# A change to a kernel

A Trainium2 kernel in raw Bass for eight cores. Each change is traced through the code before it is run; then its result is given, and at the end why.

## The inputs

From the reference program:

~~~python
D_MODEL = 1024
BATCH = 8
SEQ = 2048
DEPTH = 1
PLE_DIM = 256
POOL_WIDTH = D_MODEL // 2
POOL_GROUPS = 4
POOL_GROUP_DIM = POOL_WIDTH // POOL_GROUPS
POOL_WINDOWS = (2, 4, 8, 16)
SB_HEAD_DIM = 64
SB_HEADS = (D_MODEL // 2) // SB_HEAD_DIM
SB_WIDTH = SB_HEADS * SB_HEAD_DIM
Q_BLOCK = 128
N_BRANCHES = 2
OFF_Q = POOL_WIDTH
OFF_K = OFF_Q + SB_WIDTH
OFF_V = OFF_K + SB_WIDTH
OFF_GATE = OFF_V + SB_WIDTH
IN_WIDTH = OFF_GATE + N_BRANCHES * D_MODEL
N_GROUPS = 4
EXPERTS_PER_GROUP = 8
TOP_K_IN_GROUP = 2
D_EXPERT = D_MODEL // 2
LN_EPS = 1e-5
DEEPNORM_ALPHA = (2.0 * DEPTH) ** 0.25
DEEPNORM_BETA = (8.0 * DEPTH) ** -0.25
def setup_inputs(seed: int = 0) -> dict:
    key = jax.random.key(seed)
    ks = jax.random.split(key, 24)
    L, D = DEPTH, D_MODEL
    def nrm(k, shape, scale):
        return jax.random.normal(k, shape, jnp.float32) * scale
    col_scale = jnp.concatenate([
        jnp.ones((POOL_WIDTH + 2 * SB_WIDTH,), jnp.float32),
        jnp.full((SB_WIDTH,), DEEPNORM_BETA, jnp.float32),
        jnp.ones((N_BRANCHES * D,), jnp.float32)])
    return {
        "x": nrm(ks[0], (BATCH, SEQ, D), 1.0),
        "p": nrm(ks[1], (DEPTH, BATCH, SEQ, PLE_DIM), 1.0),
        "w_in": nrm(ks[2], (L, D, IN_WIDTH), D ** -0.5) * col_scale,
        "w_pool": nrm(ks[3], (L, POOL_GROUPS, POOL_GROUP_DIM, POOL_GROUP_DIM), POOL_GROUP_DIM ** -0.5),
        "pool_scale": 1.0 + nrm(ks[4], (L, POOL_WIDTH), 0.1),
        "w_pu": nrm(ks[5], (L, POOL_WIDTH, D), DEEPNORM_BETA * POOL_WIDTH ** -0.5),
        "w_au": nrm(ks[6], (L, SB_WIDTH, D), DEEPNORM_BETA * SB_WIDTH ** -0.5),
        "w_o": nrm(ks[7], (L, D, D), DEEPNORM_BETA * D ** -0.5),
        "ln1_g": 1.0 + nrm(ks[8], (L, D), 0.02),
        "ln1_b": nrm(ks[9], (L, D), 0.02),
        "w_rg": nrm(ks[10], (L, D, N_GROUPS), D ** -0.5),
        "b_rg": nrm(ks[11], (L, N_GROUPS), 0.01),
        "w_re": nrm(ks[12], (L, N_GROUPS, D, EXPERTS_PER_GROUP), D ** -0.5),
        "b_re": nrm(ks[13], (L, N_GROUPS, EXPERTS_PER_GROUP), 0.01),
        "w_eg": nrm(ks[14], (L, N_GROUPS, EXPERTS_PER_GROUP, D, D_EXPERT), DEEPNORM_BETA * D ** -0.5),
        "w_eu": nrm(ks[15], (L, N_GROUPS, EXPERTS_PER_GROUP, D, D_EXPERT), DEEPNORM_BETA * D ** -0.5),
        "w_ed": nrm(ks[16], (L, N_GROUPS, EXPERTS_PER_GROUP, D_EXPERT, D), DEEPNORM_BETA * D_EXPERT ** -0.5),
        "w_pg": nrm(ks[17], (L, D, D), D ** -0.5),
        "w_pp": nrm(ks[18], (L, PLE_DIM, D), DEEPNORM_BETA * PLE_DIM ** -0.5),
        "ln2_g": 1.0 + nrm(ks[19], (L, D), 0.02),
        "ln2_b": nrm(ks[20], (L, D), 0.02),
    }
~~~

## The kernel

This version passes the check below. Parts that the changes do not touch are left out, as marked.

~~~python
import numpy as np
from contextlib import ExitStack
import concourse.bass as bass
import concourse.mybir as mybir
from concourse.bass_utils import run_bass_kernel_spmd
F32 = mybir.dt.float32
BF16 = mybir.dt.bfloat16
AF = mybir.ActivationFunctionType
ALU = mybir.AluOpType
AX = mybir.AxisListType
S = 2048
D = 1024
NT = S // 128
ALPHA = 2.0 ** 0.25
EPS = 1e-5
# ... lines 16 to 27 stand in the diff
T_K = T_ONE + 32
T_E = T_K + 32
# ... lines 30 to 36 stand in the diff
        return nc.dram_tensor(name, list(shape), F32, kind="ExternalInput").ap()
    x_d = din("x", [S, D])
    pT_d = din("pT", [256, S])
    win_d = din("w_in", [D, 4096])
# ... lines 41 to 49 left out
    weg_d = din("w_eg", [NEXP * 128, 4096])
    weu_d = din("w_eu", [NEXP * 128, 4096])
    wed_d = din("w_ed", [NEXP * 128, 4096])
# ... lines 53 to 59 left out
    xs_dram = nc.dram_tensor("xsorted", [NROW, D], BF16).ap()
    ys_dram = nc.dram_tensor("ysorted", [NROW, D], F32).ap()
    acc_dram = nc.dram_tensor("accum", [S, D], F32).ap()
    out_d = nc.dram_tensor("out", [S, D], F32, kind="ExternalOutput").ap()
    with ExitStack() as es:
        arena = es.enter_context(nc.sbuf_tensor("arena", [128, ARENA_KB * 256], F32))
        ps = es.enter_context(nc.psum_tensor("ps", [128, 4096], F32))
        def sem(name):
            return es.enter_context(nc.semaphore(name))
        def R(kb, nkb, dt=F32):
            a = arena[:, int(kb * 256):int((kb + nkb) * 256)]
            return a if dt == F32 else a.bitcast(dt)
        def bank(b, n=1):
            return ps[:, b * 512:(b + n) * 512]
        def k3(ap, k):
            return ap.rearrange("p (k n) -> p k n", k=k)
        ident = R(0, 0.5)
# ... lines 77 to 81 left out
        g_bc = R(3, 4)
        b_bc = R(7, 4)
# ... lines 84 to 86 left out
        XT = k3(R(14, 32, BF16), 8)
# ... lines 88 to 90 left out
        QT = k3(R(78, 16, BF16), 4)
# ... lines 92 to 108 left out
        tabs = R(12.25, 0.75)[:, 0:NTAB]
        idbf = R(13, 0.25, BF16)
        zt = R(176, 2, BF16)
        MG = k3(R(78, 32, BF16), 8)
# ... lines 113 to 121 left out
        xr = [R(46, 4), R(50, 4)]
        rbufs = [R(54, 4), R(58, 4)]
# ... lines 124 to 131 stand in the diff
        sgb = [R(202, 2), R(204, 2)]
        RA, RB = R(46, 2), R(48, 2)
# ... lines 134 to 157 stand in the diff
        d_xs = [sem("d_xs0"), sem("d_xs1")]
# ... lines 159 to 200 left out
        s_y = sem("s_y")
# ... lines 202 to 215 left out
        s_pg = sem("s_pg")
        s_pp = sem("s_pp")
        s_sgb = sem("s_sgb")
        s_tb = sem("s_tb")
        s_acc = sem("s_acc")
# ... lines 221 to 225 left out
        s_idx = sem("s_idx")
        s_zt = sem("s_zt")
        d_z = sem("d_z")
        d_sc = sem("d_sc")
# ... lines 230 to 237 stand in the diff
        s_g = sem("s_g")
        s_u = sem("s_u")
        s_sg = sem("s_sg")
        s_h = sem("s_h")
        s_dn = sem("s_dn")
        s_ya = sem("s_ya")
# ... lines 244 to 261 stand in the diff
        for n in range(80):
# ... lines 263 to 275 left out
        UN = [(h, hf, kb) for h in range(8) for hf in range(2) for kb in range(8 * hf + 7, -1, -1)]
# ... lines 277 to 279 left out
        FIRST = [kb == 8 * hf + 7 for (h, hf, kb) in UN]
# ... lines 281 to 283 left out
        nFILL = [sum(FILL[:u]) for u in range(NU + 1)]
# ... lines 285 to 290 stand in the diff
            sp.dma_start(out=ident, in_=ident_d).then_inc(d_ident, 16)
            sp.dma_start(out=cstf, in_=cst_d).then_inc(d_cst, 16)
            sp.dma_start(out=pscale, in_=pscale_d).then_inc(d_misc, 16)
            sp.dma_start(out=g_bc, in_=ln1g_d.partition_broadcast(128)).then_inc(d_misc, 16)
            sp.dma_start(out=b_bc, in_=ln1b_d.partition_broadcast(128)).then_inc(d_misc, 16)
# ... lines 296 to 308 left out
            sp.wait_ge(s_wbf, 2)
# ... lines 310 to 323 stand in the diff
            for i in range(NT + 2):
# ... lines 325 to 328 left out
                if i >= 2:
                    t = i - 2
                    sp.wait_ge(s_acc, 2 * t + 2)
                    sp.dma_start(out=acc_dram[t * 128:(t + 1) * 128, :], in_=x1bs[t % 3]).then_inc(d_acc[t % 3], 16)
# ... lines 333 to 367 stand in the diff
            for i in range(NT):
# ... lines 369 to 373 left out
                for k in range(8):
                    ins = pe.transpose(out=ps[:, b * 1024 + k * 128: b * 1024 + (k + 1) * 128], in_=xs[b][:, k * 128:(k + 1) * 128], identity=ident)
                ins.then_inc(s_xtp, 1)
# ... lines 377 to 381 left out
            def proj(n, w, m, tc):
                free_bank(n)
                for k in range(8):
                    ins = pe.matmul(bank(n % 8), lhsT=w[:, k, m * 128:(m + 1) * 128], rhs=XT[:, k, tc * 512:(tc + 1) * 512], start=(k == 0), stop=(k == 7))
# ... lines 386 to 494 left out
            def heads(i):
# ... lines 496 to 504 left out
                for k in range(8):
                    ins = pe.matmul(ps[:, 2048:2084], lhsT=x1Tfs[b][:, k, :], rhs=wr_sb[:, k, :], start=(k == 0), stop=(k == 7))
                ins.then_inc(s_lg, 1)
                for hh in (1, 0):
                    if hh == 0:
                        pe.wait_ge(s_log, i + 1)
                    for k in range(8):
                        ins = pe.matmul(bank(4 + hh), lhsT=XTt[b][:, k, :], rhs=wpg_bf[:, k, hh * 512:(hh + 1) * 512], start=(k == 0), stop=(k == 7))
# ... lines 513 to 515 left out
                    for k in range(2):
                        ins = pe.matmul(bank(6 + hh), lhsT=pT[:, k, i * 128:(i + 1) * 128], rhs=wpp_bf[:, k, hh * 512:(hh + 1) * 512], start=(k == 0), stop=(k == 1))
                    ins.then_inc(s_pp, 1)
# ... lines 519 to 525 left out
            pe.wait_ge(s_mask, 1)
# ... lines 527 to 582 stand in the diff
                act.wait_ge(s_xtp, i + 1)
                act.copy(out=XT[:, 0:4, i * 128:(i + 1) * 128], in_=k3(bank(2 * (i % 2)), 4)).then_inc(s_xta, 1)
# ... lines 585 to 625 left out
            def weights(u):
# ... lines 627 to 631 left out
                act.activation(out=Ab[zb][:, c0:], in_=PBp[:, c0:], func=AF.Exp, scale=-1.0).then_inc(s_a, 1)
            for it in range(NU + 1):
                if it < NU:
                    soft(it)
                if it >= 1:
                    weights(it - 1)
            act.wait_ge(d_z, 16 * NZ)
            for it in range(len(GATES)):
                pb = (it % 2) * 4
                act.wait_ge(s_gp, it + 1)
                if it >= 2:
# ... lines 643 to 645 left out
            for it in range(NT + 2):
                if 1 <= it <= NT:
                    i = it - 1
                    act.wait_ge(s_x1, i + 1)
                    act.copy(out=X1B[:, i, :], in_=x1bs[i % 3]).then_inc(s_xb, 1)
                if it < NT:
                    i = it
                    st = STT[:, i, :]
# ... lines 654 to 664 left out
                if 1 <= it <= NT:
                    i = it - 1
                    act.wait_ge(s_t1, i + 1)
                    if i >= 2:
                        act.wait_ge(s_pg, 2 * (i - 1))
                    act.copy(out=XTt[i % 2][:, 0:4, :], in_=k3(bank(2), 4)).then_inc(s_ta, 1)
                    act.wait_ge(s_td, 2 * i + 1)
                    act.copy(out=XTt[i % 2][:, 4:8, :], in_=k3(bank(3), 4)).then_inc(s_ta, 1)
            act.wait_ge(s_ex, 1)
# ... lines 674 to 711 stand in the diff
                dve.wait_ge(s_xtp, i + 1)
# ... lines 713 to 789 left out
            def scale_and_bias(st, i, rstd, nb):
                v, t, y, q = st[:, 4:5], st[:, 5:6], st[:, 6:7], st[:, 7:8]
                n = 9 * i
                def then(ins):
                    nonlocal n
                    n += 1
                    ins.then_inc(rstd, 1)
                    dve.wait_ge(rstd, n)
                then(dve.tensor_scalar(out=v, in0=st[:, 1:2], scalar1=EPS, scalar2=None, op0=ALU.add))
                then(dve.tensor_scalar(out=t.bitcast(I32), in0=v.bitcast(I32), scalar1=1, scalar2=None, op0=ALU.logical_shift_right))
                then(dve.tensor_scalar(out=y.bitcast(I32), in0=t.bitcast(I32), scalar1=-1.0, scalar2=float(0x5f3759df), op0=ALU.mult, op1=ALU.add))
                for c in (3.0, 12.0, 768.0):
                    then(dve.scalar_tensor_tensor(out=q, in0=y, scalar=y, in1=v, op0=ALU.mult, op1=ALU.mult))
                    then(dve.scalar_tensor_tensor(out=y, in0=q, scalar=c, in1=y, op0=ALU.subtract, op1=ALU.mult))
                dve.scalar_tensor_tensor(out=st[:, 3:4], in0=st[:, 0:1], scalar=2.0 ** -13, in1=y, op0=ALU.mult, op1=ALU.mult)
                dve.tensor_scalar(out=st[:, 2:3], in0=y, scalar1=-2.0 ** -13, scalar2=None, op0=ALU.mult).then_inc(nb, 1)
# ... lines 806 to 849 left out
            def chain(ins):
                ins.then_inc(s_q, 1)
                nq[0] += 1
                dve.wait_ge(s_q, nq[0])
# ... lines 854 to 906 left out
            ov, ovi, df = RS[:, 0:32], RS[:, 704:736], RS[:, 736:768]
# ... lines 908 to 910 left out
            cmp_ = RA[:, 0:32 * NTHR].rearrange("p (e j) -> p e j", j=NTHR)
            chain(dve.tensor_tensor(out=cmp_, in0=cnt.unsqueeze(2).to_broadcast([128, 32, NTHR]), in1=tabrow(12, NTHR, 32), op=ALU.is_gt))
# ... lines 913 to 921 stand in the diff
            chain(dve.tensor_tensor(out=four(RA), in0=four(RB), in1=gm4, op=ALU.mult))
            chain(dve.tensor_tensor(out=four(RD), in0=four(RA), in1=by_group(mk1), op=ALU.mult))
            chain(dve.reduce_sum(out=gm, in_=RD.rearrange("p (t e) -> p t e", t=T), axis=AX.X))
            chain(dve.tensor_tensor(out=four(RE_), in0=four(RA), in1=by_group(mk2), op=ALU.mult))
            chain(dve.reduce_sum(out=m1, in_=RE_.rearrange("p (t e) -> p t e", t=T), axis=AX.X))
            chain(dve.tensor_copy(out=idx1, in_=gm))
            chain(dve.tensor_copy(out=idx2, in_=m1))
            dve.tensor_copy(out=RS[:, 0:1], in_=RS[:, 0:1]).then_inc(s_idx, 1)
            half = (NOV + 1) // 2
            for a in range(0, NOV, half):
                n = min(half, NOV - a)
                c3 = RA[:, 0:n * 32].rearrange("p (j e) -> p j e", e=32)
# ... lines 934 to 989 stand in the diff
            pool.tensor_copy(out=cbf_flat, in_=cstf[:, 0:384]).then_inc(s_cbf, 1)
            pool.wait_ge(d_ident, 16)
            pool.tensor_copy(out=idbf, in_=ident).then_inc(s_cbf, 1)
# ... lines 993 to 1063 left out
            for it in range(len(GATES)):
                pair, cc, tc = GATES[it]
                tb = etmp[it % 2]
                pool.wait_ge(s_gm, 2 * it + 2)
                pool.tensor_tensor(out=MG[:, pair * 4 + cc, tc * 512:(tc + 1) * 512], in0=tb[2], in1=tb[3], op=ALU.add).then_inc(s_mg, 1)
# ... lines 1069 to 1092 stand in the diff
                pool.tensor_tensor(out=x1bs[i % 3], in0=x1bs[i % 3], in1=g_bc, op=ALU.mult).then_inc(s_x1g, 1)
# ... lines 1094 to 1136 stand in the diff
    triU = (j[:, None] >= j[None, :]).astype(np.float32)
    ones = np.ones((128, 128), np.float32)
    mask01 = (j[:, None] < j[None, :]).astype(np.float32)
    rcs = np.zeros((4, 16), np.float32)
# ... lines 1141 to 1143 left out
    return np.ascontiguousarray(np.concatenate([triU, ones, mask01, rcs], axis=1).astype(np.float32))
# ... lines 1145 to 1175 left out
~~~

## The check

Each version is built for the chip and then run in the instruction-level simulator with its race detector on. The run must end, and the outputs must be finite and agree with the reference within bounds. A version can fail by a data race, a semaphore race, a deadlock, NaN or inf, wrong values, a read of memory that it has not written, or a refusal by the build. The simulator fills memory that was never written with NaN and refuses most reads of bytes that still belong to an earlier tile. The race detector takes semaphore waits and drains, with what follows from them, as order. Queue order serves between TensorE's matmuls and transposes, except in the row-tile case below; on another engine it does not order a compute instruction's write after an earlier compute instruction's read, whatever the distance. It also counts as data races, when nothing orders them, two engines on one PSUM bank and 32-partition quadrant, reads included; two matmuls from different row tiles of one tiling mode into one bank and quadrant; and two Pool instructions in which different Q7 cores both read or both write the same 16 partitions, the cores being counted from each operand's start partition. A wait on an engine's compute instruction covers its earlier compute instructions. Most reads of SBUF or PSUM bytes last written under another tensor's name are refused, padding included.

## Change 1, to the kernel above

~~~diff
--- before.py
+++ after.py
@@ -16,12 +16,14 @@
 NEXP = 32
 WIN = (2, 4, 8, 16)
 ARENA_KB = 207
-CAP = 192
-HC = CAP // 2
-NOV = 2 * S // (CAP + 1)
-NTILE = NEXP + NOV
-NROW = NTILE * CAP
-NTHR = (S - CAP + CAP - 1) // CAP
+CB = 144
+HB = CB // 2
+CO = 128
+NTHR = -(-(S - CB) // CO)
+NOV = max(min(n * NTHR, (2 * S - n * (CB - CO + 1)) // CO) for n in range(1, NEXP + 1))
+NROW = NEXP * CB + NOV * CO
+NSEQ = NEXP + NOV
+assert NOV == NEXP - 1
 U32 = mybir.dt.uint32
 I32 = mybir.dt.int32
 T_ONE = 12 + NTHR
@@ -30,7 +32,10 @@
 T_J = T_E + 32
 T_P = T_J + NOV
 NTAB = T_P + 1
-NZ = NROW * D // 128 // 4096 + -(-(NROW * D // 128 % 4096) // 512)
+ZCOL = NROW * D // 128
+ZCUT = [(a, min(4096, ZCOL - a)) for a in range(0, ZCOL, 4096)]
+assert ZCOL % 1024 == 0
+NZ = len(ZCUT) + -(-2 * NOV // 8)
 def build():
     nc = bass.Bass("TRN2", target_bir_lowering=False)
     def din(name, shape):
@@ -124,8 +129,8 @@
         x1bs = [R(62 + 4 * j, 4) for j in range(3)]
         LOG = k3(R(74, 2.25), NT)
         wr_sb = k3(R(76.5, 1.125), 8)
-        tb2 = [R(134, 2), R(136, 2)]
-        bnst = [R(138, 0.0625)[:, 0:12], R(138.0625, 0.0625)[:, 0:12]]
+        tb2 = [R(186, 2), R(188, 2)]
+        bnst = [R(13.25, 0.0625)[:, 0:12], R(13.3125, 0.0625)[:, 0:12]]
         STT = k3(R(206, 0.5), NT)
         x1Tfs = [k3(R(190, 4), 8), k3(R(194, 4), 8)]
         XTt = [k3(R(198, 2, BF16), 8), k3(R(200, 2, BF16), 8)]
@@ -134,24 +139,29 @@
         MA, MB, MC = R(52, 1, BF16), R(53, 1, BF16), R(54, 1, BF16)
         RD, RE_ = R(55, 2), R(57, 2)
         RS = R(59, 3)
-        w1g, w2g = R(202, 0.0625), R(202.0625, 0.0625)
-        idx1, idx2 = R(202.125, 0.0625, U32), R(202.1875, 0.0625, U32)
-        widx = R(202.25, 0.25, U32)
-        wg_s = [k3(R(110 + 24 * j, 8, BF16), 8) for j in range(3)]
-        wu_s = [k3(R(118 + 24 * j, 8, BF16), 8) for j in range(3)]
-        wd_s = [k3(R(126 + 24 * j, 8, BF16), 4) for j in range(3)]
-        xt = [k3(R(62 + 4 * j, 4, BF16)[0:HC, :], 2) for j in range(3)]
-        XTs = [k3(R(190 + 3 * j, 3, BF16), 8) for j in range(2)]
-        hT = [k3(R(196 + 1.5 * j, 1.5, BF16), 4) for j in range(2)]
-        sgx = [R(199 + 1.5 * j, 1.5) for j in range(2)]
-        ysb = [k3(R(78 + 8 * j, 8)[0:HC, :], 2) for j in range(2)]
-        xtp = [ps[:, j * 512:(j + 1) * 512].bitcast(BF16)[:, 0:4 * CAP].rearrange("p (k n) -> p k n", k=4) for j in range(2)]
-        accb = [R(14 + 4 * j, 4) for j in range(3)]
-        ya = [R(26 + 4 * j, 4) for j in range(3)]
-        yb = [R(38, 4), R(42, 4), R(46, 4)]
-        ob = [R(50, 4), R(54, 4)]
-        bnst2 = [R(58, 0.0625)[:, 0:12], R(58.0625, 0.0625)[:, 0:12]]
-        STT2 = k3(R(59, 0.5), NT)
+        w1g, w2g = R(206.5, 0.0625), R(206.5625, 0.0625)
+        idx1, idx2 = R(206.625, 0.0625, U32), R(206.6875, 0.0625, U32)
+        widx, oidx = R(206.75, 0.125, U32), R(206.875, 0.125, U32)
+        def expert_slot(kb):
+            return k3(R(kb, 8, BF16), 8), k3(R(kb + 8, 8, BF16), 8), k3(R(kb + 16, 8, BF16), 4)
+        w_b = [expert_slot(110 + 24 * j) for j in range(3)]
+        w_o = [expert_slot(78), expert_slot(14)]
+        xt_b = [k3(R(46 + 4 * j, 4, BF16)[0:HB, :], 2) for j in range(3)]
+        xt_o = [R(58, 2, BF16), R(60, 2, BF16)]
+        XTs = [k3(R(62, 2.25, BF16), 8), k3(R(65, 2, BF16), 8)]
+        hT = [k3(R(68, 1.125, BF16), 4), k3(R(69.5, 1, BF16), 4)]
+        sgx = [[R(71 + 1.125 * d2, kb) for d2 in range(2)] for kb in (1.125, 1)]
+        y_b = [k3(R(182 + 8 * j, 8)[0:HB, :], 2) for j in range(2)]
+        y_o = [R(198 + 4 * j, 4) for j in range(2)]
+        dg = [[R((38 if i < 8 else 102) + i % 8 + 0.5 * q, 0.5) for q in range(2)] for i in range(NT)]
+        def xtp(rows):
+            return [ps[:, j * 512:(j + 1) * 512].bitcast(BF16)[:, 0:4 * rows].rearrange("p (k n) -> p k n", k=4) for j in range(2)]
+        accb = [R(158 + 4 * i, 4) if i < 6 else R(110 + 4 * (i - 6), 4) for i in range(NT)]
+        ya = [R(14 + 4 * j, 4) for j in range(6)]
+        yb = [R(78 + 4 * j, 4) for j in range(6)]
+        ob = [R(46 + 4 * j, 4) for j in range(4)]
+        bnst2 = [R(13.25, 0.0625)[:, 0:12], R(13.3125, 0.0625)[:, 0:12]]
+        STT2 = k3(R(62, 0.5), NT)
         d_ident = sem("d_ident")
         d_cst = sem("d_cst")
         d_misc = sem("d_misc")
@@ -230,8 +240,14 @@
         d_wg = [sem("d_wg%d" % j) for j in range(3)]
         d_wu = [sem("d_wu%d" % j) for j in range(3)]
         d_wd = [sem("d_wd%d" % j) for j in range(3)]
-        d_x = [sem("d_x%d" % j) for j in range(3)]
-        d_y = [sem("d_y0"), sem("d_y1")]
+        d_xb = [sem("d_xb%d" % j) for j in range(3)]
+        d_xo = [sem("d_xo%d" % j) for j in range(2)]
+        d_og = [sem("d_og%d" % j) for j in range(2)]
+        d_ou = [sem("d_ou%d" % j) for j in range(2)]
+        d_od = [sem("d_od%d" % j) for j in range(2)]
+        d_yb = [sem("d_yb%d" % j) for j in range(2)]
+        d_yo = [sem("d_yo%d" % j) for j in range(2)]
+        s_dg = sem("s_dg")
         s_tr = sem("s_tr")
         s_xta2 = sem("s_xta2")
         s_xtd2 = sem("s_xtd2")
@@ -244,18 +260,18 @@
         s_yd = sem("s_yd")
         d_ln2 = sem("d_ln2")
         d_al = [sem("d_al%d" % j) for j in range(3)]
-        d_ga = [sem("d_ga%d" % j) for j in range(3)]
-        d_gb = [sem("d_gb%d" % j) for j in range(3)]
-        n_a = sem("n_a")
-        n_u = sem("n_u")
+        d_ga = [sem("d_ga%d" % j) for j in range(6)]
+        d_gb = [sem("d_gb%d" % j) for j in range(6)]
+        n_sum = sem("n_sum")
         n_bn = sem("n_bn")
         n_mv = sem("n_mv")
+        n_sd = sem("n_sd")
         n_rstd = sem("n_rstd")
         n_nb = sem("n_nb")
         n_nrm = sem("n_nrm")
         n_g = sem("n_g")
         n_b = sem("n_b")
-        d_out = [sem("d_out0"), sem("d_out1")]
+        d_out = [sem("d_out%d" % j) for j in range(4)]
         block = es.enter_context(nc.Block())
         EV = []
         ca = cd = turn = 0
@@ -285,6 +301,14 @@
         nADD = [sum(kb > 0 for (h, hf, kb) in UN[:u]) for u in range(NU + 1)]
         def pieces(c0):
             return [(c0, 512), (512, 1024)] if c0 < 512 else [(c0, 1024)]
+        def base(s):
+            return s % 2 == 0
+        def rows_of(s):
+            return CB if base(s) else CO
+        def chunks_of(s):
+            return [(0, HB), (HB, CB)] if base(s) else [(0, CO)]
+        nY = [s // 2 * 3 + s % 2 * 2 for s in range(NSEQ + 1)]
+        nDN = [2 * n for n in nY]
         GATES = [(pair, cc, tc) for pair in range(2) for cc in range(4) for tc in range(4)]
         @block.sync
         def _(sp):
@@ -310,14 +334,12 @@
             win_block(wst[1], 3).then_inc(d_wst[1], 16)
             sp.wait_ge(s_zt, 1)
             zrows = xs_dram.rearrange("r d -> (r d)").rearrange("(p n) -> p n", p=128)
-            ncol = NROW * D // 128
-            for a in range(0, ncol, 4096):
-                w = min(4096, ncol - a) // 1024 if (min(4096, ncol - a) % 1024 == 0) else 0
-                if w:
-                    sp.dma_start(out=zrows[:, a:a + 1024 * w].rearrange("p (r n) -> p r n", r=w), in_=zt[:, 0:1024].unsqueeze(1).to_broadcast([128, w, 1024])).then_inc(d_z, 16)
-                else:
-                    for a2 in range(a, ncol, 512):
-                        sp.dma_start(out=zrows[:, a2:a2 + 512], in_=zt[:, 0:512]).then_inc(d_z, 16)
+            for (a, w) in ZCUT:
+                sp.dma_start(out=zrows[:, a:a + w].rearrange("p (r n) -> p r n", n=1024), in_=zt[:, 0:1024].unsqueeze(1).to_broadcast([128, w // 1024, 1024])).then_inc(d_z, 16)
+            orows = ys_dram[NEXP * CB:NROW, :].rearrange("(p r) (h n) -> p (r h) n", p=128, h=2)
+            for a in range(0, 2 * NOV, 8):
+                w = min(8, 2 * NOV - a)
+                sp.dma_start(out=orows[:, a:a + w, :], in_=zt.bitcast(F32).unsqueeze(1).to_broadcast([128, w, 512])).then_inc(d_z, 16)
             sp.dma_start(out=tabs, in_=tab_d).then_inc(d_tab, 16)
             sp.wait_ge(s_gp, len(GATES))
             sp.dma_start(out=wr_sb, in_=wr_d.rearrange("(k p) n -> p k n", p=128)).then_inc(d_wr, 16)
@@ -333,35 +355,31 @@
             sp.wait_ge(s_x1, NT)
             sp.dma_start(out=g_bc, in_=ln2g_d.partition_broadcast(128)).then_inc(d_ln2, 16)
             sp.dma_start(out=b_bc, in_=ln2b_d.partition_broadcast(128)).then_inc(d_ln2, 16)
-            def load_rows(j):
-                if j >= 3:
-                    sp.wait_ge(s_tr, j - 2)
-                sp.dma_start(out=xt[j % 3], in_=xs_dram[j * CAP:(j + 1) * CAP, :].rearrange("(p q) n -> p q n", q=2)).then_inc(d_x[j % 3], 16)
+            def load_rows(e):
+                sp.dma_start(out=xt_b[e % 3], in_=xs_dram[e * CB:(e + 1) * CB, :].rearrange("(p q) n -> p q n", q=2)).then_inc(d_xb[e % 3], 16)
+            sp.wait_ge(s_idx, 2)
             sp.wait_ge(d_sc, 16 * 2 * NT)
             for t in range(3):
                 sp.wait_ge(d_acc[t], 16 * ((NT - t + 2) // 3))
-            load_rows(0)
-            load_rows(1)
-            for i in range(3):
-                sp.dma_start(out=accb[i], in_=acc_dram[i * 128:(i + 1) * 128, :]).then_inc(d_al[i], 16)
-            for j in range(NTILE):
-                if j + 2 < NTILE:
-                    load_rows(j + 2)
-                sp.wait_ge(s_ya, 2 * j + 2)
-                sp.wait_ge(s_yd, 2 * j + 2)
-                sp.dma_start(out=ys_dram[j * CAP:(j + 1) * CAP, :].rearrange("(p q) n -> p q n", q=2), in_=ysb[j % 2]).then_inc(d_y[j % 2], 16)
+            for e in range(3):
+                load_rows(e)
+            for e in range(NEXP):
+                if e + 3 < NEXP:
+                    sp.wait_ge(s_tr, 2 * e + 1)
+                    load_rows(e + 3)
+                sp.wait_ge(s_ya, nY[2 * e + 1])
+                sp.wait_ge(s_yd, nY[2 * e + 1])
+                sp.dma_start(out=ys_dram[e * CB:(e + 1) * CB, :].rearrange("(p q) n -> p q n", q=2), in_=y_b[e % 2]).then_inc(d_yb[e % 2], 16)
+                if e >= NEXP - 3:
+                    g = e - (NEXP - 3)
+                    sp.wait_ge(s_dn, nDN[2 * e + 1])
+                    for i in range(6 * g, min(6 * g + 6, NT)):
+                        sp.dma_start(out=accb[i], in_=acc_dram[i * 128:(i + 1) * 128, :]).then_inc(d_al[g], 16)
             for i in range(NT):
-                if i >= 3:
-                    sp.wait_ge(n_a, i - 2)
-                    sp.dma_start(out=accb[i % 3], in_=acc_dram[i * 128:(i + 1) * 128, :]).then_inc(d_al[i % 3], 16)
-                if i >= 2:
-                    sp.wait_ge(n_b, i - 1)
-                    sp.dma_start(out=out_d[(i - 2) * 128:(i - 1) * 128, :], in_=ob[i % 2]).then_inc(d_out[i % 2], 16)
-            for i in range(NT - 2, NT):
                 sp.wait_ge(n_b, i + 1)
-                sp.dma_start(out=out_d[i * 128:(i + 1) * 128, :], in_=ob[i % 2]).then_inc(d_out[i % 2], 16)
-            sp.wait_ge(d_out[0], 16 * (NT // 2))
-            sp.wait_ge(d_out[1], 16 * (NT // 2))
+                sp.dma_start(out=out_d[i * 128:(i + 1) * 128, :], in_=ob[i % 4]).then_inc(d_out[i % 4], 16)
+            for j in range(4):
+                sp.wait_ge(d_out[j], 16 * (NT // 4))
         @block.tensor
         def _(pe):
             pe.wait_ge(d_ident, 16)
@@ -527,56 +545,89 @@
             pe.matmul(bank(0), lhsT=mask01, rhs=MA, start=True, stop=False)
             pe.matmul(bank(0)[:, 32:512], lhsT=ones_bf, rhs=MB[:, 0:480], start=False, stop=True)
             pe.matmul(bank(1)[:, 0:32], lhsT=ones_bf, rhs=MB[:, 480:512], start=True, stop=True).then_inc(s_rank, 1)
-            def rows_T(j):
-                pe.wait_ge(d_x[j % 3], 16 * (j // 3 + 1))
-                if j >= 1:
-                    pe.wait_ge(s_xta2, j)
-                    pe.wait_ge(s_xtd2, j)
+            def rows_T(s):
+                n = s // 2
+                if base(s):
+                    pe.wait_ge(d_xb[n % 3], 16 * (n // 3 + 1))
+                else:
+                    pe.wait_ge(d_xo[n % 2], 16 * (n // 2 + 1))
+                if s >= 1:
+                    pe.wait_ge(s_xta2, s)
+                    pe.wait_ge(s_xtd2, s)
+                tp = xtp(rows_of(s))
                 for k in range(8):
-                    for q in range(2):
-                        ins = pe.transpose(out=xtp[k // 4][:, k % 4, q * HC:(q + 1) * HC], in_=xt[j % 3][:, q, k * 128:(k + 1) * 128], identity=idbf[0:HC, 0:HC])
+                    for q, (a, b) in enumerate(chunks_of(s)):
+                        rows = xt_b[n % 3][:, q, :] if base(s) else xt_o[n % 2]
+                        ins = pe.transpose(out=tp[k // 4][:, k % 4, a:b], in_=rows[:, k * 128:(k + 1) * 128], identity=idbf[0:b - a, 0:b - a])
                 ins.then_inc(s_tr, 1)
-            def gate_up(j):
-                b, s3 = j % 2, j % 3
-                pe.wait_ge(s_xta2, j + 1)
-                pe.wait_ge(s_xtd2, j + 1)
+            def gate_up(s):
+                n, rows = s // 2, rows_of(s)
+                pe.wait_ge(s_xta2, s + 1)
+                pe.wait_ge(s_xtd2, s + 1)
+                wg, wu, wd = w_b[n % 3] if base(s) else w_o[n % 2]
                 for d2 in range(2):
-                    n = 2 * j + d2
-                    pe.wait_ge(d_wg[s3], 16 * (j // 3 + 1))
-                    if n >= 2:
-                        pe.wait_ge(s_sg, n - 1)
+                    if base(s):
+                        pe.wait_ge(d_wg[n % 3], 16 * (n // 3 + 1))
+                    else:
+                        pe.wait_ge(d_og[n % 2], 16 * (n // 2 + 1))
+                    if s >= 1:
+                        pe.wait_ge(s_sg, 2 * s + d2 - 1)
                     for c in range(2):
                         for k in range(8):
-                            ins = pe.matmul(bank(2 + d2)[:, c * CAP:(c + 1) * CAP], lhsT=wg_s[s3][:, k, (2 * d2 + c) * 128:(2 * d2 + c + 1) * 128], rhs=XTs[b][:, k, :], start=(k == 0), stop=(k == 7))
+                            ins = pe.matmul(bank(2 + d2)[:, c * rows:(c + 1) * rows], lhsT=wg[:, k, (2 * d2 + c) * 128:(2 * d2 + c + 1) * 128], rhs=XTs[s % 2][:, k, :], start=(k == 0), stop=(k == 7))
                     ins.then_inc(s_g, 1)
-                    pe.wait_ge(d_wu[s3], 16 * (j // 3 + 1))
-                    if n >= 2:
-                        pe.wait_ge(s_h, n - 1)
+                    if base(s):
+                        pe.wait_ge(d_wu[n % 3], 16 * (n // 3 + 1))
+                    else:
+                        pe.wait_ge(d_ou[n % 2], 16 * (n // 2 + 1))
+                    if s >= 1:
+                        pe.wait_ge(s_h, 2 * s + d2 - 1)
                     for c in range(2):
                         for k in range(8):
-                            ins = pe.matmul(bank(4 + d2)[:, c * CAP:(c + 1) * CAP], lhsT=wu_s[s3][:, k, (2 * d2 + c) * 128:(2 * d2 + c + 1) * 128], rhs=XTs[b][:, k, :], start=(k == 0), stop=(k == 7))
+                            ins = pe.matmul(bank(4 + d2)[:, c * rows:(c + 1) * rows], lhsT=wu[:, k, (2 * d2 + c) * 128:(2 * d2 + c + 1) * 128], rhs=XTs[s % 2][:, k, :], start=(k == 0), stop=(k == 7))
                     ins.then_inc(s_u, 1)
-            def down(j):
-                b, s3 = j % 2, j % 3
-                pe.wait_ge(s_h, 2 * j + 2)
-                pe.wait_ge(d_wd[s3], 16 * (j // 3 + 1))
-                for m in range(2):
-                    n = 2 * j + m
+            def down(s):
+                n = s // 2
+                pe.wait_ge(s_h, 2 * s + 2)
+                if base(s):
+                    pe.wait_ge(d_wd[n % 3], 16 * (n // 3 + 1))
+                else:
+                    pe.wait_ge(d_od[n % 2], 16 * (n // 2 + 1))
+                wd = (w_b[n % 3] if base(s) else w_o[n % 2])[2]
+                for m, (a, b) in enumerate(chunks_of(s)):
                     for hh in range(2):
-                        if n >= 1:
-                            pe.wait_ge(s_yd if hh else s_ya, n)
+                        if nY[s] + m:
+                            pe.wait_ge(s_yd if hh else s_ya, nY[s] + m)
                         for dc in range(4):
-                            ins = pe.matmul(bank(6 + hh)[0:HC, :], lhsT=hT[b][:, dc, m * HC:(m + 1) * HC], rhs=wd_s[s3][:, dc, hh * 512:(hh + 1) * 512], start=(dc == 0), stop=(dc == 3))
+                            ins = pe.matmul(bank(6 + hh)[0:b - a, :], lhsT=hT[s % 2][:, dc, a:b], rhs=wd[:, dc, hh * 512:(hh + 1) * 512], start=(dc == 0), stop=(dc == 3))
                         ins.then_inc(s_dn, 1)
             pe.wait_ge(s_idx, 1)
             rows_T(0)
-            for j in range(NTILE + 1):
-                if j + 1 < NTILE:
-                    rows_T(j + 1)
-                if j < NTILE:
-                    gate_up(j)
-                if j >= 1:
-                    down(j - 1)
+            for s in range(NSEQ + 1):
+                if s + 1 < NSEQ:
+                    rows_T(s + 1)
+                if s < NSEQ:
+                    gate_up(s)
+                if s >= 1:
+                    down(s - 1)
+            pe.wait_ge(s_dg, 2 * NT)
+            for i in range(NT):
+                b = i % 6
+                pe.wait_ge(d_al[i // 6], 16 * min(6, NT - i // 6 * 6))
+                if i == 0:
+                    pe.wait_ge(s_ya, nY[NSEQ])
+                    pe.wait_ge(s_yd, nY[NSEQ])
+                if i >= 4:
+                    pe.wait_ge(n_nrm, i - 3)
+                pe.wait_ge(d_ga[b], 16 * (i // 6 + 1))
+                pe.wait_ge(d_gb[b], 16 * (i // 6 + 1))
+                for hh in range(2):
+                    to = bank(i % 4 * 2 + hh)
+                    half = slice(hh * 512, (hh + 1) * 512)
+                    pe.matmul(to, lhsT=ident, rhs=accb[i][:, half], start=True, stop=False)
+                    pe.matmul(to, lhsT=dg[i][0], rhs=ya[b][:, half], start=False, stop=False)
+                    ins = pe.matmul(to, lhsT=dg[i][1], rhs=yb[b][:, half], start=False, stop=True)
+                ins.then_inc(n_sum, 1)
         @block.scalar
         def _(act):
             for i in range(NT):
@@ -674,38 +725,44 @@
             act.activation(out=RS[:, 64:128], in_=RS[:, 64:128], func=AF.Exp).then_inc(s_exa, 1)
             act.wait_ge(s_ex, 2)
             act.activation(out=RS[:, 32:48], in_=RS[:, 32:48], func=AF.Exp).then_inc(s_exa, 1)
-            def rows_a(j):
-                act.wait_ge(s_tr, j + 1)
-                if j >= 2:
-                    act.wait_ge(s_u, 2 * (j - 1))
-                act.copy(out=XTs[j % 2][:, 0:4, :], in_=xtp[0]).then_inc(s_xta2, 1)
-            def silu(j):
+            def rows_a(s):
+                act.wait_ge(s_tr, s + 1)
+                if s >= 2:
+                    act.wait_ge(s_u, 2 * (s - 1))
+                act.copy(out=XTs[s % 2][:, 0:4, :], in_=xtp(rows_of(s))[0]).then_inc(s_xta2, 1)
+            def silu(s):
                 for d2 in range(2):
-                    n = 2 * j + d2
-                    act.wait_ge(s_g, n + 1)
-                    if n >= 2:
-                        act.wait_ge(s_h, n - 1)
-                    act.activation(out=sgx[d2], in_=bank(2 + d2)[:, 0:2 * CAP], func=AF.Silu).then_inc(s_sg, 1)
-            def out_a(j):
-                if j >= 2:
-                    act.wait_ge(d_y[j % 2], 16 * (j // 2))
-                for m in range(2):
-                    act.wait_ge(s_dn, 4 * j + 2 * m + 1)
-                    act.copy(out=ysb[j % 2][:, m, 0:512], in_=bank(6)[0:HC, :]).then_inc(s_ya, 1)
+                    act.wait_ge(s_g, 2 * s + d2 + 1)
+                    if s >= 1:
+                        act.wait_ge(s_h, 2 * s + d2 - 1)
+                    act.activation(out=sgx[s % 2][d2], in_=bank(2 + d2)[:, 0:2 * rows_of(s)], func=AF.Silu).then_inc(s_sg, 1)
+            def out_a(s):
+                n = s // 2
+                if n >= 2:
+                    act.wait_ge((d_yb if base(s) else d_yo)[n % 2], 16 * (n // 2))
+                for m, (a, b) in enumerate(chunks_of(s)):
+                    act.wait_ge(s_dn, nDN[s] + 2 * m + 1)
+                    act.copy(out=y_b[n % 2][:, m, 0:512] if base(s) else y_o[n % 2][:, 0:512], in_=bank(6)[0:b - a, :]).then_inc(s_ya, 1)
             rows_a(0)
-            for j in range(NTILE + 1):
-                if j + 1 < NTILE:
-                    rows_a(j + 1)
-                if j < NTILE:
-                    silu(j)
-                if j >= 1:
-                    out_a(j - 1)
-            for i in range(NT):
-                st = STT2[:, i, :]
-                act.wait_ge(n_nb, i + 1)
-                if i >= 2:
-                    act.wait_ge(d_out[i % 2], 16 * (i // 2))
-                act.activation(out=ob[i % 2], in_=yb[i % 3], func=AF.Identity, scale=st[:, 2:3], bias=st[:, 3:4]).then_inc(n_nrm, 1)
+            for s in range(NSEQ + 1):
+                if s + 1 < NSEQ:
+                    rows_a(s + 1)
+                if s < NSEQ:
+                    silu(s)
+                if s >= 1:
+                    out_a(s - 1)
+            for it in range(NT + 1):
+                if it < NT:
+                    st = STT2[:, it, :]
+                    act.wait_ge(n_mv, it + 1)
+                    act.activation(out=st[:, 4:5], in_=st[:, 1:2], func=AF.Sqrt, bias=EPS).then_inc(n_sd, 1)
+                if it >= 1:
+                    i = it - 1
+                    st = STT2[:, i, :]
+                    act.wait_ge(n_nb, i + 1)
+                    if i >= 4:
+                        act.wait_ge(d_out[i % 4], 16 * (i // 4))
+                    act.activation(out=ob[i % 4], in_=ps[:, i % 4 * 1024:i % 4 * 1024 + 1024], func=AF.Identity, scale=st[:, 2:3], bias=st[:, 3:4]).then_inc(n_nrm, 1)
         @block.vector
         def _(dve):
             for i in range(NT):
@@ -913,9 +970,9 @@
             chain(dve.reduce_sum(out=ov, in_=cmp_, axis=AX.X))
             chain(dve.tensor_tensor_scan(out=ovi, data0=tabs[:, T_ONE:T_ONE + 32], data1=ov, initial=0.0, op0=ALU.mult, op1=ALU.add))
             chain(dve.tensor_tensor(out=df, in0=ovi, in1=ov, op=ALU.subtract))
-            chain(dve.scalar_tensor_tensor(out=df, in0=df, scalar=float(CAP), in1=tabs[:, T_K:T_K + 32], op0=ALU.mult, op1=ALU.add))
+            chain(dve.scalar_tensor_tensor(out=df, in0=df, scalar=float(CO), in1=tabs[:, T_K:T_K + 32], op0=ALU.mult, op1=ALU.add))
             rk = bank(0)
-            chain(dve.scalar_tensor_tensor(out=RB.rearrange("p (t e) -> p t e", t=T), in0=rk.rearrange("p (t e) -> p t e", t=T), scalar=float(CAP),
+            chain(dve.scalar_tensor_tensor(out=RB.rearrange("p (t e) -> p t e", t=T), in0=rk.rearrange("p (t e) -> p t e", t=T), scalar=float(CB),
                                            in1=df.unsqueeze(1).to_broadcast([128, T, 32]), op0=ALU.is_ge, op1=ALU.mult))
             chain(dve.tensor_tensor(out=RB, in0=RB, in1=rk, op=ALU.add))
             chain(dve.tensor_tensor(out=RB.rearrange("p (t e) -> p t e", t=T), in0=RB.rearrange("p (t e) -> p t e", t=T), in1=tabrow(T_E, 32), op=ALU.add))
@@ -934,56 +991,59 @@
                 chain(dve.tensor_tensor(out=c3, in0=ovi.unsqueeze(1).to_broadcast([128, n, 32]), in1=tabs[:, T_J + a:T_J + a + n].unsqueeze(2).to_broadcast([128, n, 32]), op=ALU.is_le))
                 chain(dve.reduce_sum(out=RB[:, a:a + n], in_=c3, axis=AX.X))
             chain(dve.tensor_scalar(out=RB[:, 0:NOV], in0=RB[:, 0:NOV], scalar1=128.0, scalar2=tabs[:, T_P:T_P + 1], op0=ALU.mult, op1=ALU.add))
-            dve.tensor_copy(out=widx[:, 0:NOV], in_=RB[:, 0:NOV]).then_inc(s_idx, 1)
-            def rows_d(j):
-                dve.wait_ge(s_tr, j + 1)
-                if j >= 2:
-                    dve.wait_ge(s_u, 2 * (j - 1))
-                dve.tensor_copy(out=XTs[j % 2][:, 4:8, :], in_=xtp[1]).then_inc(s_xtd2, 1)
-            def act_mul(j):
-                if j >= 2:
-                    dve.wait_ge(s_dn, 4 * (j - 1))
+            chain(dve.tensor_copy(out=widx[:, 0:NOV], in_=RB[:, 0:NOV]))
+            tj = tabs[:, T_J:T_J + NOV]
+            chain(dve.tensor_scalar(out=RB[:, 0:NOV], in0=tj, scalar1=ovi[:, 31:32], scalar2=float(2 * NROW), op0=ALU.is_ge, op1=ALU.mult))
+            chain(dve.scalar_tensor_tensor(out=RB[:, 0:NOV], in0=tj, scalar=float(CO), in1=RB[:, 0:NOV], op0=ALU.mult, op1=ALU.add))
+            dve.tensor_scalar(out=oidx[:, 0:NOV], in0=RB[:, 0:NOV], scalar1=tabs[:, T_P:T_P + 1], scalar2=float(NEXP * CB), op0=ALU.add, op1=ALU.add).then_inc(s_idx, 1)
+            def rows_d(s):
+                dve.wait_ge(s_tr, s + 1)
+                if s >= 2:
+                    dve.wait_ge(s_u, 2 * (s - 1))
+                dve.tensor_copy(out=XTs[s % 2][:, 4:8, :], in_=xtp(rows_of(s))[1]).then_inc(s_xtd2, 1)
+            def act_mul(s):
+                if s >= 2:
+                    dve.wait_ge(s_dn, nDN[s - 1])
                 for d2 in range(2):
-                    n = 2 * j + d2
-                    dve.wait_ge(s_u, n + 1)
-                    dve.wait_ge(s_sg, n + 1)
-                    dve.tensor_tensor(out=hT[j % 2][:, 2 * d2:2 * d2 + 2, :], in0=k3(bank(4 + d2)[:, 0:2 * CAP], 2), in1=k3(sgx[d2], 2), op=ALU.mult).then_inc(s_h, 1)
-            def out_d2(j):
-                if j >= 2:
-                    dve.wait_ge(d_y[j % 2], 16 * (j // 2))
-                for m in range(2):
-                    dve.wait_ge(s_dn, 4 * j + 2 * m + 2)
-                    dve.tensor_copy(out=ysb[j % 2][:, m, 512:1024], in_=bank(7)[0:HC, :]).then_inc(s_yd, 1)
+                    dve.wait_ge(s_u, 2 * s + d2 + 1)
+                    dve.wait_ge(s_sg, 2 * s + d2 + 1)
+                    dve.tensor_tensor(out=hT[s % 2][:, 2 * d2:2 * d2 + 2, :], in0=k3(bank(4 + d2)[:, 0:2 * rows_of(s)], 2), in1=k3(sgx[s % 2][d2], 2), op=ALU.mult).then_inc(s_h, 1)
+            def out_d2(s):
+                n = s // 2
+                if n >= 2:
+                    dve.wait_ge((d_yb if base(s) else d_yo)[n % 2], 16 * (n // 2))
+                for m, (a, b) in enumerate(chunks_of(s)):
+                    dve.wait_ge(s_dn, nDN[s] + 2 * m + 2)
+                    dve.tensor_copy(out=y_b[n % 2][:, m, 512:1024] if base(s) else y_o[n % 2][:, 512:1024], in_=bank(7)[0:b - a, :]).then_inc(s_yd, 1)
             rows_d(0)
-            for j in range(NTILE + 1):
-                if j + 1 < NTILE:
-                    rows_d(j + 1)
-                if j < NTILE:
-                    act_mul(j)
-                if j >= 1:
-                    out_d2(j - 1)
+            for s in range(NSEQ + 1):
+                if s + 1 < NSEQ:
+                    rows_d(s + 1)
+                if s < NSEQ:
+                    act_mul(s)
+                if s >= 1:
+                    out_d2(s - 1)
             dve.wait_ge(d_ln2, 32)
-            for i in range(NT):
-                b = i % 3
-                st = STT2[:, i, :]
-                dve.wait_ge(d_al[b], 16 * (i // 3 + 1))
-                dve.wait_ge(d_ga[b], 16 * (i // 3 + 1))
-                dve.scalar_tensor_tensor(out=ya[b], in0=ya[b], scalar=w1g[:, i:i + 1], in1=accb[b], op0=ALU.mult, op1=ALU.add).then_inc(n_a, 1)
-                dve.wait_ge(n_a, i + 1)
-                dve.wait_ge(d_gb[b], 16 * (i // 3 + 1))
-                dve.scalar_tensor_tensor(out=yb[b], in0=yb[b], scalar=w2g[:, i:i + 1], in1=ya[b], op0=ALU.mult, op1=ALU.add).then_inc(n_u, 1)
-                dve.wait_ge(n_u, i + 1)
-                dve.bn_stats(out=bnst2[i % 2][:, 0:6], in_=yb[b][:, 0:512]).then_inc(n_bn, 1)
-                dve.bn_stats(out=bnst2[i % 2][:, 6:12], in_=yb[b][:, 512:1024]).then_inc(n_bn, 1)
-                dve.wait_ge(n_bn, 2 * i + 2)
-                dve.bn_aggr(out=st[:, 0:2], in_=bnst2[i % 2]).then_inc(n_mv, 1)
-                dve.wait_ge(n_mv, i + 1)
-                scale_and_bias(st, i, n_rstd, n_nb)
-                if i >= 1:
-                    dve.wait_ge(n_nrm, i)
-                    dve.tensor_tensor(out=ob[(i - 1) % 2], in0=ob[(i - 1) % 2], in1=g_bc, op=ALU.mult).then_inc(n_g, 1)
-            dve.wait_ge(n_nrm, NT)
-            dve.tensor_tensor(out=ob[(NT - 1) % 2], in0=ob[(NT - 1) % 2], in1=g_bc, op=ALU.mult).then_inc(n_g, 1)
+            for it in range(NT + 2):
+                if it < NT:
+                    st, bn = STT2[:, it, :], bnst2[it % 2]
+                    dve.wait_ge(n_sum, it + 1)
+                    dve.bn_stats(out=bn[:, 0:6], in_=bank(it % 4 * 2)).then_inc(n_bn, 1)
+                    dve.bn_stats(out=bn[:, 6:12], in_=bank(it % 4 * 2 + 1)).then_inc(n_bn, 1)
+                    dve.wait_ge(n_bn, 2 * it + 2)
+                    dve.bn_aggr(out=st[:, 0:2], in_=bn).then_inc(n_mv, 1)
+                if 1 <= it <= NT:
+                    st = STT2[:, it - 1, :]
+                    dve.wait_ge(n_sd, it)
+                    dve.reciprocal(out=st[:, 2:3], in_=st[:, 4:5]).then_inc(n_rstd, 1)
+                    dve.wait_ge(n_rstd, it)
+                    dve.scalar_tensor_tensor(out=st[:, 3:4], in0=st[:, 0:1], scalar=-1.0, in1=st[:, 2:3], op0=ALU.mult, op1=ALU.mult).then_inc(n_nb, 1)
+                if it >= 2:
+                    o = ob[(it - 2) % 4]
+                    dve.wait_ge(n_nrm, it - 1)
+                    dve.tensor_tensor(out=o, in0=o, in1=g_bc, op=ALU.mult).then_inc(n_g, 1)
+                    dve.wait_ge(n_g, it - 1)
+                    dve.tensor_tensor(out=o, in0=o, in1=b_bc, op=ALU.add).then_inc(n_b, 1)
         @block.gpsimd
         def _(pool):
             pool.wait_ge(d_cst, 16)
@@ -1069,24 +1129,22 @@
             pool.wait_ge(s_mg, len(GATES))
             pool.dma_start(out=pT, in_=pT_d.rearrange("(k p) n -> p k n", p=128)).then_inc(d_wpp, 16)
             pool.dma_start(out=wpp_bf, in_=wpp_d.rearrange("(k p) n -> p k n", p=128)).then_inc(d_wpp, 16)
-            last = pool.to_reg(NEXP * 128 - 1)
-            def load_expert(j):
-                s3 = j % 3
-                if j >= 3:
-                    pool.wait_ge(s_u, 2 * (j - 2))
-                if j < NEXP:
-                    rows = slice(j * 128, (j + 1) * 128)
-                    pool.dma_start(out=wg_s[s3].rearrange("p k n -> p (k n)"), in_=weg_d[rows, :]).then_inc(d_wg[s3], 16)
-                    pool.dma_start(out=wu_s[s3].rearrange("p k n -> p (k n)"), in_=weu_d[rows, :]).then_inc(d_wu[s3], 16)
-                    if j >= 3:
-                        pool.wait_ge(s_dn, 4 * (j - 2))
-                    pool.dma_start(out=wd_s[s3].rearrange("p k n -> p (k n)"), in_=wed_d[rows, :]).then_inc(d_wd[s3], 16)
-                else:
-                    off = bass.IndirectOffsetOnAxis(ap=widx[:, j - NEXP:j - NEXP + 1], axis=0)
-                    pool.indirect_dma_start(out=wg_s[s3].rearrange("p k n -> p (k n)"), out_offset=None, in_=weg_d, in_offset=off, bounds_check=last, oob_is_err=False).then_inc(d_wg[s3], 16)
-                    pool.indirect_dma_start(out=wu_s[s3].rearrange("p k n -> p (k n)"), out_offset=None, in_=weu_d, in_offset=off, bounds_check=last, oob_is_err=False).then_inc(d_wu[s3], 16)
-                    pool.wait_ge(s_dn, 4 * (j - 2))
-                    pool.indirect_dma_start(out=wd_s[s3].rearrange("p k n -> p (k n)"), out_offset=None, in_=wed_d, in_offset=off, bounds_check=last, oob_is_err=False).then_inc(d_wd[s3], 16)
+            last_w = pool.to_reg(NEXP * 128 - 1)
+            last_r = pool.to_reg(NROW - 1)
+            def flat(w):
+                return w.rearrange("p k n -> p (k n)")
+            def load_gate(e):
+                pool.dma_start(out=flat(w_b[e % 3][0]), in_=weg_d[e * 128:(e + 1) * 128, :]).then_inc(d_wg[e % 3], 16)
+            def load_up(e):
+                pool.dma_start(out=flat(w_b[e % 3][1]), in_=weu_d[e * 128:(e + 1) * 128, :]).then_inc(d_wu[e % 3], 16)
+            def load_down(e):
+                pool.dma_start(out=flat(w_b[e % 3][2]), in_=wed_d[e * 128:(e + 1) * 128, :]).then_inc(d_wd[e % 3], 16)
+            def fetch(o, m, w_d, arrived):
+                pool.indirect_dma_start(out=flat(w_o[o % 2][m]), out_offset=None, in_=w_d, in_offset=bass.IndirectOffsetOnAxis(ap=widx[:, o:o + 1], axis=0),
+                                        bounds_check=last_w, oob_is_err=False).then_inc(arrived[o % 2], 16)
+            def fetch_rows(o):
+                pool.indirect_dma_start(out=xt_o[o % 2], out_offset=None, in_=xs_dram, in_offset=bass.IndirectOffsetOnAxis(ap=oidx[:, o:o + 1], axis=0),
+                                        bounds_check=last_r, oob_is_err=False).then_inc(d_xo[o % 2], 16)
             pool.wait_ge(d_misc, 64)
             for i in range(NT):
                 pool.wait_ge(s_nrm, i + 1)
@@ -1094,43 +1152,70 @@
                 pool.wait_ge(s_x1g, i + 1)
                 pool.tensor_tensor(out=x1bs[i % 3], in0=x1bs[i % 3], in1=b_bc, op=ALU.add).then_inc(s_x1, 1)
                 if i == 0:
-                    load_expert(0)
-            pool.wait_ge(s_tb, 2 * NT)
-            pool.wait_ge(s_acc, 2 * NT)
-            load_expert(1)
-            load_expert(2)
+                    load_gate(0)
+                    load_up(0)
+                    load_down(0)
+                    load_gate(1)
+            pool.wait_ge(s_y, NT)
+            load_up(1)
+            load_down(1)
+            pool.wait_ge(s_pg, 2 * NT)
+            pool.wait_ge(s_pp, 2 * NT)
+            load_gate(2)
+            load_up(2)
+            load_down(2)
             pool.wait_ge(s_xb, NT)
             pool.wait_ge(s_idx, 1)
             for i in range(NT):
                 for idx in (idx1, idx2):
                     pool.indirect_dma_start(out=xs_dram, out_offset=bass.IndirectOffsetOnAxis(ap=idx[:, i:i + 1], axis=0), in_=X1B[:, i, :], in_offset=None).then_inc(d_sc, 16)
             pool.wait_ge(s_idx, 2)
-            for j in range(3, NTILE):
-                load_expert(j)
-            def gather(i):
-                b = i % 3
-                if i >= 3:
-                    pool.wait_ge(n_u, i - 2)
-                    pool.wait_ge(n_nrm, i - 2)
+            fetch(0, 0, weg_d, d_og)
+            fetch(0, 1, weu_d, d_ou)
+            fetch(0, 2, wed_d, d_od)
+            pool.wait_ge(d_sc, 16 * 2 * NT)
+            fetch_rows(0)
+            fetch_rows(1)
+            fetch(1, 0, weg_d, d_og)
+            fetch(1, 1, weu_d, d_ou)
+            fetch(1, 2, wed_d, d_od)
+            for i in range(NT):
+                for q, w in enumerate((w1g, w2g)):
+                    pool.tensor_scalar(out=dg[i][q], in0=ident, scalar1=w[:, i:i + 1], scalar2=None, op0=ALU.mult).then_inc(s_dg, 1)
+            for s in range(NSEQ):
+                n = s // 2
+                pool.wait_ge(s_u, 2 * s + 2)
+                if base(s):
+                    if n + 3 < NEXP:
+                        load_gate(n + 3)
+                        load_up(n + 3)
+                        pool.wait_ge(s_dn, nDN[s + 1])
+                        load_down(n + 3)
+                else:
+                    if n + 2 < NOV:
+                        fetch_rows(n + 2)
+                        fetch(n + 2, 0, weg_d, d_og)
+                        fetch(n + 2, 1, weu_d, d_ou)
+                        pool.wait_ge(s_dn, nDN[s + 1])
+                        fetch(n + 2, 2, wed_d, d_od)
+                    pool.wait_ge(s_ya, nY[s + 1])
+                    pool.wait_ge(s_yd, nY[s + 1])
+                    pool.indirect_dma_start(out=ys_dram, out_offset=bass.IndirectOffsetOnAxis(ap=oidx[:, n:n + 1], axis=0), in_=y_o[n % 2], in_offset=None,
+                                            bounds_check=last_r, oob_is_err=False).then_inc(d_yo[n % 2], 16)
+            for j in range(2):
+                pool.wait_ge(d_yb[j], 16 * ((NEXP - j + 1) // 2))
+                pool.wait_ge(d_yo[j], 16 * ((NOV - j + 1) // 2))
+            for i in range(NT):
+                b = i % 6
+                if i >= 6:
+                    pool.wait_ge(n_sum, i - 5)
                 pool.indirect_dma_start(out=ya[b], out_offset=None, in_=ys_dram, in_offset=bass.IndirectOffsetOnAxis(ap=idx1[:, i:i + 1], axis=0)).then_inc(d_ga[b], 16)
                 pool.indirect_dma_start(out=yb[b], out_offset=None, in_=ys_dram, in_offset=bass.IndirectOffsetOnAxis(ap=idx2[:, i:i + 1], axis=0)).then_inc(d_gb[b], 16)
-            pool.wait_ge(d_y[0], 16 * ((NTILE + 1) // 2))
-            pool.wait_ge(d_y[1], 16 * (NTILE // 2))
-            gather(0)
-            gather(1)
-            for i in range(NT):
-                if i + 2 < NT:
-                    gather(i + 2)
-                if i >= 1:
-                    pool.wait_ge(n_g, i)
-                    pool.tensor_tensor(out=ob[(i - 1) % 2], in0=ob[(i - 1) % 2], in1=b_bc, op=ALU.add).then_inc(n_b, 1)
-            pool.wait_ge(n_g, NT)
-            pool.tensor_tensor(out=ob[(NT - 1) % 2], in0=ob[(NT - 1) % 2], in1=b_bc, op=ALU.add).then_inc(n_b, 1)
     return nc
 def make_tables():
     e = np.arange(32)
-    row = np.concatenate([np.arange(4, 0, -1), np.arange(8, 0, -1), CAP + CAP * np.arange(NTHR), np.ones(32),
-                          (NEXP - 1) * CAP - CAP * e, CAP * e, np.arange(NOV)]).astype(np.float32)
+    row = np.concatenate([np.arange(4, 0, -1), np.arange(8, 0, -1), CB + CO * np.arange(NTHR), np.ones(32),
+                          (NEXP - 1) * CB - CB * e, CB * e, np.arange(NOV)]).astype(np.float32)
     return np.concatenate([np.broadcast_to(row, (128, row.size)), np.arange(128, dtype=np.float32)[:, None]], axis=1).astype(np.float32)
 def make_consts():
     j = np.arange(128)
~~~

### Trace

1. Hunks in order.
- Constants: CAP 192 becomes CB=144 and CO=128; NTHR, NOV, NROW, NZ change.
- Layout: tb2 and bnst move; new w_b, w_o, xt_b, xt_o, y_b, y_o, dg, accb, ya, yb, ob.
- Semaphores: d_xb, d_xo, d_og, d_ou, d_od, d_yb, d_yo, s_dg, n_sum, n_sd.
- SP: zero fill of xs and of the ys overflow rows, row loads, stores, accb loads.
- PE: mixed-size sequence, then the final sum in PSUM.
- ACT and DVE: expert stages and final norm rewritten.
- DVE routing: oidx. Pool: expert loads, dg, indirect row reads and stores, gathers. Tables.

2. Constants. NTHR = ceil(1904/128) = 15. For n=3, NOV = min(45, 4045//128=31) = 31, and larger n gives no more, so the assert holds. NROW = 4608+3968 = 8576, NSEQ = 63. ZCOL = 68608 = 67·1024; ZCUT has 17 pieces. `-(-2 * NOV // 8)` = 8, which equals the trips over 62 in steps of 8, so NZ = 25. NTAB = 155, within the 192 columns of `tabs`. `cmp_` needs 480 of RA's 512; the half loop needs 16·32 = 512.

3. Routing rows. An expert e with rank r≥144 gets e·144 + r + before·128 + 31·144 − 144e = 4608 + (r−144) + 128·before. That matches `float(NEXP * CB)` in oidx. An unused tile adds 17152 and falls above `last_r`=8575; the largest used row is 4608+30·128+127 = 8575. widx for an unused tile is at least 4096, above `last_w`. Each RB step is chained, and the last write raises s_idx to 2.

4. An unused overflow tile skips the row read. Could xt_o hold NaN? Its bytes at 58–62 KB were RE_ and RS under the same tensor `arena`. If tiles 0 or 1 were unused, odd bf16 patterns could pass through PE; that step's store uses the same out-of-range oidx and is dropped, which keeps them from ysorted but does not rule out a failure by NaN on the way. XTs, hT and PSUM are overwritten by later steps, and `start=True` overwrites the banks. Nothing reaches an output. The mean load is 128 against 144, so a few used tiles are also likely.

5. Zero fill. orows is [128, 62, 512] fp32 and its source is all 512 fp32 words of zt. All share d_z, and ACT waits for the full 16·25 before the gates. Later Pool writes to xs and ys follow from that through the gates.

6. Layout of the expert stage.
- xt_b is 46–58 over RA, RB and others. SP waits `s_idx, 2` before the loads, which covers the last RB read.
- xt_o 58–62 covers RS; Pool waits s_idx 2 as well.
- w_o[1] (14–38) and dg (38–46) need X1B free if it lies there, and d_sc is waited first. w_o[0] (78–102) and dg (102–110) replace MG, after s_y.
- XTs takes 2304 and 2048 bytes, hT 1152 and 1024, sgx 1152 each: all fit.
- w1g to oidx end at exactly 207 KB, and oidx has 32 columns for 31.
- bnst at 13.25 starts where idbf ends.
- Occupants of 134–182 before this stage are left out, as are those of 186–190 before tb2 and the increments of s_y. Those early loads cannot be checked further.

7. PE sequence. nY runs 0,2,3,5,6,…,95. For s=0, the chunks are (0,72),(72,144) with transposes into bf16 offsets 144k+72q: even lengths on 4-byte starts, which is what the Trainium skill's PSUM page requires for 2-byte transposes to land at their own addresses. Gate outputs take 288 of a bank's 512 columns. The second column group's start clears bits after the first group has finished, so no sum is lost.

8. Reuse at s=1, d2=0: PE waits s_sg≥1 and s_h≥1, which are step 0's. sgx is shared between parities, and silu waits s_h≥2s+d2−1, the multiply of the previous step on the same buffer. XTs waits s_u≥2(s−1), the gate_up of s−2. hT waits nDN[s−1], through down(s−2). Banks 6 and 7 wait for nY[s]+m. All are exact.

9. Is there a cycle? Pool at s=0 waits s_dn≥nDN[1]=4, needing PE iteration 1: rows_T(2) comes from SP's initial three loads, gate_up(1) from fetch(0). At s=1 Pool waits down(1), in PE iteration 2, needing row tile xt_o[1] and base expert 1, both issued before. out_a for n=2 waits for d_yb or d_yo of n=0, issued without needing n=2. At s=61 Pool has no fetch and waits nY[62]=93. No cycle appears.

10. Stores. d_yb reaches 256 on both; d_yo reaches 16·16 and 16·15, matching the waits. SP's ys stores and Pool's indirect stores overlap in time but hit rows below 4608 and from 4608 up. Each slot has one transfer in flight, so no semaphore is met by a mix.

11. Final buffers. accb group 0 (158–182) is w_b[2], last used by expert 29; SP loads it after nDN[59]. Group 1 is w_b[0], expert 30; group 2 is w_b[1], expert 31. d_al totals 6, 6 and 4 DMAs, and PE waits the full totals. ya and yb reuse w_o after s_ya≥93, behind down(61). Gather 6 waits n_sum≥1.

12. Final PSUM. At i=0 PE waits for 95 on s_ya and s_yd, covering every earlier bank read by both engines. At i=4 it waits n_nrm≥1; the ACT read follows n_nb, which follows bn_stats, so DVE is done as well. ACT reads banks only after bn_aggr, so no two engines meet on one. The three fp32 matmuls accumulate acc + w1·ya + w2·yb: dg is ident times a per-partition weight, diagonal, so its transpose is itself. Pool's tensor_scalar touches only SBUF, and PE waits s_dg 32.

13. Is bnst2 rewritten too soon? At it=2, bn[0] was read by aggr(0). DVE's iteration 1 waited n_sd≥1, and ACT gave that after n_mv≥1. It closes. ob slot 0 at i=4 waits d_out[0]≥16. The in-place g and b steps wait n_nrm and n_g.

14. Progress at it=15: sum(15) needs nrm(11), which needs n_nb≥12 from DVE's iteration 12 and the store of ob 7, whose n_b comes from iteration 9. DVE's 17th trip waits n_nrm 16, which ACT issues after n_nb 16. It ends. SP waits 64 on each d_out.

15. New operand: `func=AF.Sqrt, bias=EPS`. The Trainium skill's ScalarE page allows an immediate bias, and its sqrt error is far under the bounds usual here. Whether this builder takes a nonzero float there is not shown by the printed lines, so it stays a residual risk. The reciprocal is VectorE's.

16. Weighing: no visible fault. The riskiest new access is the accb load over w_b slots, closed by `sp.wait_ge(s_dn, nDN[2 * e + 1])`. What remains is the hidden tenants behind the early expert loads and the float bias. The forecast is a pass.

Verdict before the run: it passes the check (chance of passing: 66 in 100).

### Result

The version passed the check. It also gave the right result on a Trainium2 chip.

## Why change 1 passed

A near version failed with a data race:

~~~text
RaceCondition: Single-core race (core 0)
WRITE(arena) without proper synchronization with prior op READ(arena) which is DVE instruction #761, but this WRITE is only synchronized with DVE instructions through #760.
Prior Instruction I-17792 : DVE TensorTensor out=[dt.bfloat16@arena_set+34816:[[105984, 128], [1, 288]]] in=[dt.float32@ps_set+2048:[[4096, 128], [1, 288]], dt.float32@arena_set+18176:[[52992, 128], [1, 288]]] op=AluOpType.mult  update:S[s_h]++1
Current Instruction I-14880 : ACT Activation out=[dt.float32@arena_set+18176:[[52992, 128], [1, 256]]] in=[dt.float32@ps_set+1024:[[4096, 128], [1, 256]], 0, 1, 0] func=ActivationFunctionType.Silu  update:S[s_sg]++1
~~~

From that version to this one:

~~~diff
--- before.py
+++ after.py
@@ -36,4 +36,5 @@
 ZCUT = [(a, min(4096, ZCOL - a)) for a in range(0, ZCOL, 4096)]
 assert ZCOL % 1024 == 0
+NZ = len(ZCUT) + -(-2 * NOV // 8)
 def build():
     nc = bass.Bass("TRN2", target_bir_lowering=False)
@@ -150,5 +151,5 @@
         XTs = [k3(R(62, 2.25, BF16), 8), k3(R(65, 2, BF16), 8)]
         hT = [k3(R(68, 1.125, BF16), 4), k3(R(69.5, 1, BF16), 4)]
-        sgx = [[R(71 + 1.125 * d2, 1.125) for d2 in range(2)], [R(71 + 1.125 * d2, 1) for d2 in range(2)]]
+        sgx = [[R(71 + 1.125 * d2, kb) for d2 in range(2)] for kb in (1.125, 1)]
         y_b = [k3(R(182 + 8 * j, 8)[0:HB, :], 2) for j in range(2)]
         y_o = [R(198 + 4 * j, 4) for j in range(2)]
@@ -336,4 +337,8 @@
             for (a, w) in ZCUT:
                 sp.dma_start(out=zrows[:, a:a + w].rearrange("p (r n) -> p r n", n=1024), in_=zt[:, 0:1024].unsqueeze(1).to_broadcast([128, w // 1024, 1024])).then_inc(d_z, 16)
+            orows = ys_dram[NEXP * CB:NROW, :].rearrange("(p r) (h n) -> p (r h) n", p=128, h=2)
+            for a in range(0, 2 * NOV, 8):
+                w = min(8, 2 * NOV - a)
+                sp.dma_start(out=orows[:, a:a + w, :], in_=zt.bitcast(F32).unsqueeze(1).to_broadcast([128, w, 512])).then_inc(d_z, 16)
             sp.dma_start(out=tabs, in_=tab_d).then_inc(d_tab, 16)
             sp.wait_ge(s_gp, len(GATES))
@@ -682,5 +687,5 @@
                 if it >= 1:
                     weights(it - 1)
-            act.wait_ge(d_z, 16 * len(ZCUT))
+            act.wait_ge(d_z, 16 * NZ)
             for it in range(len(GATES)):
                 pb = (it % 2) * 4
@@ -729,6 +734,6 @@
                 for d2 in range(2):
                     act.wait_ge(s_g, 2 * s + d2 + 1)
-                    if s >= 2:
-                        act.wait_ge(s_h, 2 * s + d2 - 3)
+                    if s >= 1:
+                        act.wait_ge(s_h, 2 * s + d2 - 1)
                     act.activation(out=sgx[s % 2][d2], in_=bank(2 + d2)[:, 0:2 * rows_of(s)], func=AF.Silu).then_inc(s_sg, 1)
             def out_a(s):
~~~

The place where this could most easily have broken is the reuse of the `sgx` bytes. `sgx` gives both parities the same start, `R(71 + 1.125 * d2, kb)`, so `silu(s)` overwrites what the multiply of step s−1 reads. The guard is `act.wait_ge(s_h, 2 * s + d2 - 1)`. The multiply (s−1, d2) raises s_h to 2(s−1)+d2+1, which is that number.

The near version had no such wait at step 1, and from step 2 on it waited for `2 * s + d2 - 3`, the multiply of step s−2. Its message fits the d2=0 buffer: arena offset 18176 is 71·256, the DVE read covers 288 columns (a base step), and the ACT write covers 256 (an overflow step).

Its other waits stop one DVE instruction short. `s_g` for d2=0 is raised before PE waits on s_h for the up matmul, so it carries only `rows_d(s)`, which DVE issues just before `act_mul(s-1)`; #760 is likely that copy.

The deciding rule comes from the message and the code: a write needs a semaphore path from the earlier read on another engine. The rewritten `sgx` expression yields the same addresses. No run isolates the zero-fill lines.

The trace in hindsight. The forecast was right. Step 8 decided it, noting that `sgx` is shared between parities and that silu waits for the previous step's multiply, exactly the near version's fault.

Step 6, "sgx 1152 each": the overflow views take 1024 bytes; only the base views take 1152. Step 6 also counts all occupants of 134–182 as left out, but one is printed: `zt = R(176, 2, BF16)`, at 176–178 KB. Step 14, "DVE's 17th trip waits n_nrm 16": the 17th trip (it=16) waits 15; the 18th (it=17) waits 16.

Step 6 left the tenants under the early expert loads open because the lines are left out, and step 15 left open the float bias and guessed at "bounds usual here". The pass settles, for the simulator, that these do not fail the check; the right result on the chip is reported separately.

To carry over. When buffers of alternating steps are given the same start address, recount every writer's wait against the reader of the immediately preceding step, and check whether a semaphore reached through a third engine really covers that read.
